# A change to a kernel

A Trainium2 kernel in raw Bass. Each change is traced through the code before it is run; then its result is given, and at the end why.

## The inputs

From the reference program:

~~~python
D_MODEL = 1024
BATCH = 1
SEQ = 256
DEPTH = 1
MIX_WIDTH = D_MODEL
MLA_WIDTH = MIX_WIDTH // 2
RET_WIDTH = MIX_WIDTH - MLA_WIDTH
MLA_HEADS = 4
MLA_NOPE_DIM = 128
MLA_ROPE_DIM = 64
MLA_QK_DIM = MLA_NOPE_DIM + MLA_ROPE_DIM
MLA_V_DIM = MLA_WIDTH // MLA_HEADS
MLA_Q_RANK = 256
MLA_KV_RANK = 128
Q_BLOCK = 128
RET_HEADS = 4
RET_HEAD_DIM = RET_WIDTH // RET_HEADS
RET_CHUNK = 128
MEM_TOKENS = 256
CROSS_HEADS = 4
CROSS_HEAD_DIM = D_MODEL // CROSS_HEADS
N_GROUPS = 4
EXPERTS_PER_GROUP = 8
N_EXPERTS = N_GROUPS * EXPERTS_PER_GROUP
TOP_K = 2
EXPERT_FF = 256
ROPE_BASE = 10000.0
EPS = 1e-6
NEG_INF = -1e30
IN_SPLITS = (MLA_Q_RANK, MLA_KV_RANK, MLA_ROPE_DIM, RET_WIDTH, RET_WIDTH, RET_WIDTH, RET_WIDTH)
IN_COLS = sum(IN_SPLITS)
DEPTH_2 = 2
HEAD_DIM = 64
FOX_HEADS = 8
FOX_WIDTH = FOX_HEADS * HEAD_DIM
POOL_GROUPS = 4
POOL_WINDOWS = (2, 4, 8, 16)
POOL_WIDTH = D_MODEL - FOX_WIDTH
POOL_GROUP_DIM = POOL_WIDTH // POOL_GROUPS
RWKV_HEADS = D_MODEL // HEAD_DIM
def setup_inputs(seed=0):
    out = dict(first_inputs(seed))
    for name, value in second_inputs(seed + 1).items():
        if name != "x":
            out[name + "_2"] = value
    return out
def setup_inputs(seed=0):
    import zlib
    import numpy as np
    out = dict(_drawn_inputs(seed))
    spreads = {}
    factors = {'mla_q_norm_g': 7.082,
     'mla_kv_norm_g': 8.0,
     'mla_q_qk_g': 8.0,
     'mla_k_qk_g': 8.0,
     'ret_gn_g': 13.815,
     'cross_norm_g': 8.0,
     'mem_norm_g': 4.01,
     'cross_q_qk_g': 4.271,
     'cross_k_qk_g': 4.673,
     'hy_f_bias_2': 21.808,
     'hy_q_gain_2': 118.944,
     'hy_k_gain_2': 123.4,
     'rw_k_k_2': 200.0,
     'rw_ln_b_2': 200.0,
     'moe_norm_g': 8.0,
     'router_b_group': 8.0,
     'router_b_expert': 8.0,
     'ffn_norm_2': 3.246,
     'hy_pool_scale_2': 33.063,
     'rw_w0_2': 3.654,
     'rw_w1_2': 8.0,
     'rw_w2_2': 8.0,
     'rw_a0_2': 2.776,
     'rw_a1_2': 3.354,
     'rw_a2_2': 3.321,
     'rw_k_a_2': 20.662,
     'rw_r_k_2': 2.979,
     'rw_ln_w_2': 44.842}
    for name, (base, spread) in spreads.items():
        noise = np.random.default_rng([zlib.crc32(name.encode()), seed]).standard_normal(out[name].shape)
        drawn = base * np.exp(spread * noise) if base else spread * noise
        out[name] = __import__('jax').numpy.asarray(drawn.astype(out[name].dtype))
    for name, factor in factors.items():
        out[name] = (out[name] * factor).astype(out[name].dtype)
    return out
~~~

## The kernel

This version passes the check below. Parts that the changes do not touch are left out, as marked.

~~~python
import itertools
from contextlib import ExitStack
import numpy as np
import concourse.bass as bass
from concourse import mybir
F32 = mybir.dt.float32
R32 = mybir.dt.float32r
I32 = mybir.dt.int32
ALU = mybir.AluOpType
ACT = mybir.ActivationFunctionType
AX = mybir.AxisListType
P = 128
S = 256
T = S // P
D = 1024
KD = D // P
EPS = 1e-6
NEG = -1e30
QR, KVR, RD, RW = 256, 128, 64, 512
H, ND, VD = 4, 128, 128
QK = ND + RD
IN1 = QR + KVR + RD + 4 * RW
G, EPG, FF = 4, 8, 256
FH, HD, FW = 8, 64, 512
IN2 = 4 * FW + FH + FW
# ... lines 26 to 107 left out
def build(nc, out, phases="ABCDEFGO", **A):
    ctx = ExitStack()
    with ctx:
# ... lines 111 to 123 left out
        def sem(name):
            if name not in sems:
                sems[name] = ctx.enter_context(nc.semaphore(name))
            return sems[name]
        def dram2(name, i=0):
            return A[name][i]
# ... lines 130 to 136 left out
        full = {r: sem(f"full_{r}") for r in RINGS}
        moved = {r: sem(f"moved_{r}") for r in RINGS}
# ... lines 139 to 143 left out
        def fill(pe, ring, name):
            n, size = filled[ring], len(RINGS[ring])
            filled[ring] += 1
            jobs[name] = (ring, n)
            if n >= size:
                pe.wait_ge(moved[ring], moves(ring, n - size + 1))
            return RINGS[ring][n % size]
        def take(eng, ring, name):
            n = taken[ring]
            assert jobs[name] == (ring, n), (name, jobs[name], ring, n)
            taken[ring] += 1
            eng.wait_ge(full[ring], n + 1)
            return RINGS[ring][n % len(RINGS[ring])]
# ... lines 157 to 160 left out
        def await_moved(eng, *names):
            need = {}
            for name in names:
                ring, n = jobs[name]
                need[ring] = max(need.get(ring, 0), n + 1)
            for ring, n in need.items():
                eng.wait_ge(moved[ring], moves(ring, n))
        def drained(eng, *rings):
# ... lines 169 to 171 left out
        SLOT, SLOTS, MORE = 2048, 8, 9
        ring_w = sb_both("ring_w", SLOTS * SLOT)
        arrived = [sem(f"arrived_{i}") for i in range(SLOTS + MORE)]
        units = []
        unit_at = {}
        released = {}
        next_slot = [0]
# ... lines 179 to 181 left out
        def slot_view(slots, parts, kt, cols, as_rounded=False):
# ... lines 183 to 202 left out
        def unit(name, src, kt, cols, parts=P, slot=None, pieces=None):
            s = next_slot[0] if slot is None else slot
            next_slot[0] = (s + 1) % SLOTS
            views[name] = (s,), parts, kt, cols
            place(name, (s,), [(src, None)] if pieces is None else pieces(unit_view_at(name)))
# ... lines 208 to 211 left out
        def weights(pe, name, last_job=None):
            n = unit_at[name]
            _, _, slots, value = units[n]
            pe.wait_ge(arrived[slots[0]], value)
            if last_job is not None:
                released[n] = last_job
            return unit_view(name)
        def stream(sp, names):
            for name in names:
# ... lines 221 to 228 left out
                if name.startswith("w_ro."):
                    await_moved(sp, "HT1.0.1")
                    step = ("0.0", "0.4", "1.0", "1.4").index(name[5:])
                    if step:
                        peek(sp, f"dY{step - 1}.1.1")
                if (slots[0] >= SLOTS and name != "late_const") or name.startswith("f1"):
                    late = fence.get(name.split(".")[0], ()) if slots[0] < 15 else ("ro.1",)
                    if name.startswith("f1") and slots[0] in slot_fence:
                        late = (slot_fence[slots[0]],)
                    for job in late:
                        ring, k = jobs[job if job in jobs else "cols"]
# ... lines 240 to 252 stand in the diff
            starts = list(range(first_col, n_cols, 512))
            early = 2 if second is not None else 0
            order = [(c, 0) for c in starts[:early]] + [(c, 1) for c in starts[:early]]
            order += [(c, t) for c in starts[early:] for t in range(T)]
            for c, t in order:
# ... lines 258 to 261 left out
                w_ = min(512, n_cols - c)
                step = max(1, min(kt, SLOT // w_))
# ... lines 264 to 269 left out
                mm.then_inc(full[rings[t]], 1)
# ... lines 271 to 289 left out
        X = sb("X", [P, T, D])
        const = sb_both("const", CONSTANTS.shape[1])
        cols = sb("cols", [P, P + 2 + KD])
# ... lines 293 to 300 left out
        def C(name):
            a, b = CONST[name]
            return const[:, a:b]
        ident = C("ident")
        def col(name, n, i=0):
            return cols[:, COL[name] + i:COL[name] + i + n]
# ... lines 307 to 319 left out
        def bc(ap, n, axis):
            v = ap.unsqueeze(axis)
            shape = list(v.shape)
            shape[axis] = n
            return v.to_broadcast(shape)
        hT = view(0, KD, S)
        mixT = view(2048, KD, S)
        xn = view(4096, T, D)
        sq = xn
# ... lines 329 to 332 left out
        def norm_act(act, u, src, xn=xn, sq=sq, dst_stat=0, ready=None, by_row=False):
            for t in range(T):
# ... lines 335 to 339 left out
                to, x_ = xn[:, t], src[:, t]
                if by_row:
                    to, x_ = to.rearrange("q (k p) -> q p k", k=KD), x_.rearrange("q (p k) -> q p k", k=KD)
                nc.scalar.activation(to, x_, ACT.Copy,
                                     scale=stat[:, dst_stat + 2 + t:dst_stat + 3 + t]).then_inc(sem(f"xn_{u}"), 1)
# ... lines 345 to 352 left out
        def norm_pe(pe, u, xn=xn, tiles=range(T), ring="D"):
# ... lines 354 to 376 left out
        def norm_linear(pe, u, name, n_cols, rings, first=True, between=None):
# ... lines 378 to 383 left out
            linear(pe, name, hT, n_cols, rings, second=second, between=between)
        hT_high, hT_low = view_r(2048, KD, S), view_r(0, KD, S)
        def three_passes(out, lhsT, rhs, first, last):
            nc.tensor.matmul(out, lhsT[0], rhs[0], start=first, stop=False)
# ... lines 388 to 395 stand in the diff
            c, k0 = parts_of(name)[n]
            _, _, kt, w_ = views[f"{name}.{c}.{k0}"]
            return view_r(high_places[name][n % len(high_places[name])], kt, w_)
        def part_high_act(act, name, n):
            c, k0 = parts_of(name)[n]
            _, _, slots, value = units[unit_at[f"{name}.{c}.{k0}"]]
            act.wait_ge(arrived[slots[0]], value)
            if n >= len(high_places[name]):
                peek(act, f"{name}.{parts_of(name)[n - len(high_places[name])][0]}.1")
            nc.scalar.copy(part_high(name, n), unit_view(f"{name}.{c}.{k0}")).then_inc(sem("w_high"), 1)
        def part_low_dve(dve, name, n):
            c, k0 = parts_of(name)[n]
            whole = f"{name}.{c}.{k0}"
            dve.wait_ge(sem("w_high"), HIGHS_FROM[name] + n + 1)
            kt = views[whole][2]
            for p_ in (slice(0, kt // 2), slice(kt // 2, kt)):
                nc.vector.tensor_tensor(unit_view(whole, True)[:, p_], unit_view(whole)[:, p_],
                                        part_high(name, n)[:, p_].bitcast(F32), ALU.subtract).then_inc(sem("w_low"), 1)
        def norm_split_dve(dve, u, gain, t, gi=0, halves=range(2)):
            tok = slice(t * P, (t + 1) * P)
            for half in halves:
                h4 = slice(half * 4, half * 4 + 4)
                norm_half_dve(dve, u, gain, t, half, gi=gi)
                await_moved(dve, f"hT_{u}.{t}.{half}")
# ... lines 420 to 427 stand in the diff
            if not both_first:
                keep_running(pe, 3)
# ... lines 430 to 435 stand in the diff
                    if c_ != c:
                        continue
                    whole = f"{name}.{c}.{k0}"
                    _, _, kt, w_ = views[whole]
                    released[unit_at[whole]] = f"{name}.{c}.1"
                    high, low = part_high(name, n), unit_view(whole, True)
                    for k in range(k0, k0 + kt):
                        if (k - k0) % (kt // 2) == 0 and t == 0:
                            pe.wait_ge(sem("w_low"), COUNT_FROM[name] + 2 * n + 1 + (k - k0) // (kt // 2))
                        if k % 4 == 0:
                            pe.wait_ge(sem("x_low"), COUNT_FROM[u] + 2 * t + k // 4 + 1)
                        mm = three_passes(ps[:, 0:w_], (hT_high[:, k, tok], hT_low[:, k, tok]),
                                          (high[:, k - k0], low[:, k - k0]), k == 0, k == KD - 1)
                mm.then_inc(full[rings[t]], 1)
        rows_in = view(11264, P)
        n_const1, n_const2 = CONST["decay"][1], CONST["sel"][1]
        q_g, k_g, bias_e, bias_g, fbias = (rowsmall[:, 0:QK], rowsmall[:, QK:2 * QK], rowsmall[:, 384:416],
# ... lines 453 to 459 left out
        def start_sp(sp):
            sp.dma_start(const[:, 0:P], A["const_table"][:, 0:P]).then_inc(sem("ident_in"), 16)
            sp.dma_start(X[:, 0], A["x"][0, 0:P]).then_inc(sem("x_in"), 16)
            sp.dma_start(X[:, 1], A["x"][0, P:S]).then_inc(sem("x_in"), 16)
# ... lines 464 to 469 left out
        def small_sp(sp):
            for dst, name in ((q_g, "mla_q_qk_g"), (k_g, "mla_k_qk_g"), (bias_e, "router_b_expert"),
                              (bias_g, "router_b_group"), (fbias, "hy_f_bias_2")):
                sp.dma_start(dst, A[name].to_broadcast([P, dst.shape[1]])).then_inc(sem("rowsmall_in"), 16)
            for i, name in enumerate(("hy_q_gain_2", "hy_k_gain_2")):
                for half in range(2):
                    sp.dma_start(cols[half * HD:(half + 1) * HD, P + i:P + i + 1],
                                 A[name][0].unsqueeze(1)).then_inc(sem("gain2_in"), 16)
# ... lines 478 to 487 left out
        def start_pe(pe):
# ... lines 489 to 491 left out
            nc.tensor.transpose(ps[:, 0:NROWS], rows_in[0:NROWS, :], ident[0:NROWS, 0:NROWS]).then_inc(full["D"], 1)
        def start_dve(dve):
            ps = take(dve, "D", "cols")
            nc.vector.tensor_copy(cols[:, 0:NROWS], ps[:, 0:NROWS]).then_inc(moved["D"], 1)
# ... lines 496 to 522 left out
        def rope(eng, ve, link, x, n, half, t, scratch, step, done=None):
# ... lines 524 to 554 left out
        if "A" in phases:
            linear_units("w_in", dram2("w_in"), IN1)
            unit("w_uq", A["mla_w_uq"][0].rearrange("(k p) n -> p k n", p=P), 2, H * QK)
            unit("w_ukv", A["mla_w_ukv"][0].rearrange("(k p) n -> p k n", p=P), 1, H * 2 * P)
            if "B" in phases:
# ... lines 560 to 566 stand in the diff
                pe.wait_ge(sem("cn"), 2 * (t + 1))
                ps = fill(pe, "D", f"cT.{t}")
                for k in range(3):
                    mm = nc.tensor.transpose(ps[:, k * P:(k + 1) * P], cn[:, t, k * P:(k + 1) * P], ident)
# ... lines 571 to 573 left out
            for c, w_ in ((0, 512), (1, 256)):
                for t in range(T):
# ... lines 576 to 579 left out
                    mm.then_inc(full["AD"[t]], 1)
            for c in range(2):
                for t in range(T):
                    ps = fill(pe, "AD"[t], f"ukv.{c}.{t}")
                    nc.tensor.matmul(ps[:, :], cT[:, 2, t * P:(t + 1) * P], ukv[:, 0, c * 512:(c + 1) * 512],
                                     start=True, stop=True).then_inc(full["AD"[t]], 1)
# ... lines 586 to 589 left out
            for j in range(2):
                for hp in range(2):
# ... lines 592 to 596 left out
                    mm.then_inc(full["AD"[hp]], 1)
                for hp in range(2):
# ... lines 599 to 603 left out
                    mm.then_inc(full["AD"[hp]], 1)
            await_moved(pe, "ropeT.1.0", "ropeT.1.1")
            pe.wait_ge(sem("zeros"), 1)
# ... lines 607 to 672 left out
            out_linear(pe, "w_out", mixT, lambda t: await_moved(pe, f"roT.{t}"), lambda: norm_pe(pe, "b", tiles=(0,)))
        def copy_chunk_act(act, name, dst):
            ps = take(act, "A", name)
            nc.scalar.copy(dst, ps[:, 0:dst.shape[1]] if len(dst.shape) == 2 else
                           ps[:, 0:dst.shape[1] * dst.shape[2]].rearrange("p (a b) -> p a b", a=dst.shape[1])
                           ).then_inc(moved["A"], 1)
        def copy_chunk_dve(dve, name, dst):
            ps = take(dve, "D", name)
            nc.vector.tensor_copy(dst, ps[:, 0:dst.shape[1]] if len(dst.shape) == 2 else
                                  ps[:, 0:dst.shape[1] * dst.shape[2]].rearrange("p (a b) -> p a b", a=dst.shape[1])
                                  ).then_inc(moved["D"], 1)
        def mixA_act(act):
# ... lines 685 to 687 left out
            for c in range(5):
                w_ = min(512, IN1 - c * 512)
# ... lines 690 to 693 left out
                if c == 1:
                    part_high_act(act, "w_in", 4)
                    part_high_act(act, "w_in", 5)
                    await_moved(act, "w_in.0.0", "w_in.0.1")
# ... lines 698 to 707 left out
            await_moved(act, "w_in.4.0", "w_in.4.1")
            rg = proj[:, :, O["rg"]:O["rg"] + RW]
            nc.scalar.activation(rg, rg, ACT.Silu).then_inc(sem("gate"), 1)
            for c, w_ in ((0, 512), (1, 256)):
                ps = take(act, "A", f"uq.{c}.0")
                nc.scalar.copy(qk[:, 0, 0].rearrange("p h d -> p (h d)")[:, c * 512:c * 512 + w_], ps[:, 0:w_]).then_inc(moved["A"], 1)
# ... lines 714 to 744 left out
        def mixA_pool(pool):
# ... lines 746 to 753 left out
            nc.gpsimd.memset(ropeT[RD:P], 0.0).then_inc(sem("zeros"), 1)
            pool.wait_ge(sem("zeros"), 1)
# ... lines 756 to 761 left out
        def mixA_dve(dve):
# ... lines 763 to 770 left out
            for c in range(5):
                w_ = min(512, IN1 - c * 512)
# ... lines 773 to 776 left out
                if c == 1:
                    dve.wait_ge(sem("rstd_lat"), 1)
                    await_moved(dve, "w_in.0.1")
# ... lines 780 to 786 left out
            for t in range(T):
                ps = take(dve, "D", f"cT.{t}")
                nc.vector.tensor_tensor(cT[:, :, t * P:(t + 1) * P], ps[:, 0:3 * P].rearrange("p (k n) -> p k n", k=3),
                                        bc(col("mla_q_norm_g", 3), P, 2), ALU.mult).then_inc(moved["D"], 1)
            for c, w_ in ((0, 512), (1, 256)):
                ps = take(dve, "D", f"uq.{c}.1")
                nc.vector.tensor_copy(qk[:, 1, 0].rearrange("p h d -> p (h d)")[:, c * 512:c * 512 + w_], ps[:, 0:w_]).then_inc(moved["D"], 1)
# ... lines 794 to 797 left out
                nc.vector.tensor_copy(val[:, 1, 2 * c:2 * c + 2], v[:, :, ND:]).then_inc(moved["D"], 1)
# ... lines 799 to 801 left out
            for t in range(T):
                q_ = qk[:, t].rearrange("p j h d -> p (j h) d")
                s_ = scr[:, 0:8 * QK].rearrange("p (a b) -> p a b", a=8)
# ... lines 805 to 810 left out
            dve.wait_ge(sem("rowsmall_in"), 80)
# ... lines 812 to 830 left out
                    nc.vector.tensor_copy(dst[0:n, j, 2:4], ps[0:n, :].rearrange("p (a b) -> p a b", a=2)).then_inc(moved["D"], 1)
# ... lines 832 to 852 left out
                nc.vector.tensor_copy(ro[:, t].rearrange("p h d -> p (h d)"), ps[:, :]).then_inc(moved["D"], 1)
# ... lines 854 to 904 left out
        def heads_act(act, u, src, n, at, tiles, sq=sq):
            w_ = src.shape[2] // n
# ... lines 907 to 958 left out
        def cross_act(act):
# ... lines 960 to 965 left out
            for t in range(T):
                for hp in range(2):
                    ps = take(act, "A", f"cscore.{t}.{hp}")
                    act.wait_ge(sem("cnmax"), 2 * t + hp + 1)
                    for i in range(2):
                        n = 4 * t + 2 * hp + i
                        e = nc.scalar.activation(csc[:, 2 * hp + i, t], ps[:, i * S:(i + 1) * S], ACT.Exp,
                                                 bias=stat[:, 224 + n:225 + n], accum_out=stat[:, 232 + n:233 + n])
# ... lines 974 to 1140 left out
                released[unit_at[f"moe.gu.{q}.{i}.{j}"]] = f"moe.gu.{q}" if i else (sem("gate_half"), q + 1)
# ... lines 1142 to 1310 left out
        def moe_dve(dve):
# ... lines 1312 to 1317 left out
                V.tensor_copy(logit[:, t], ps[:, 0:36]).then_inc(moved["D"], 1)
# ... lines 1319 to 1368 left out
            V.tensor_copy(place_of, by_tile).then_inc(moved["D"], 1)
            ps = take(dve, "D", "count")
            V.tensor_copy(count, ps[:, 0:NE]).then_inc(moved["D"], 1)
# ... lines 1372 to 1390 left out
            def add_scatter(q):
                for t in range(T):
                    for c in range(2):
                        ps = take(dve, "Z", f"x.{q}.{c}.{t}")
                        V.tensor_tensor(X[:, t, c * 512:(c + 1) * 512], X[:, t, c * 512:(c + 1) * 512], ps[:, :],
                                        ALU.add).then_inc(moved["Z"], 1)
# ... lines 1397 to 1465 left out
        def split(high, low, value, done):
            links["dve"](nc.vector.tensor_copy(high, value))
            return nc.vector.tensor_tensor(low, value, high.bitcast(F32), ALU.subtract).then_inc(done, 1)
        def add_swiglu(ph, u, layer, after, fenced, gu_slots=GU_SLOTS, d_slots=D_SLOTS):
# ... lines 1470 to 1485 left out
            def cut(dve, piece_no):
# ... lines 1487 to 1490 left out
                if piece == 0:
                    _, _, slots, value = units[unit_at[f"{u}.{'d' if kind == 2 else 'gu'}.{c}"]]
                    dve.wait_ge(arrived[slots[0]], value)
# ... lines 1494 to 1502 left out
                s_ = slice(piece * k, (piece + 1) * k)
                split(h[:, s_], low_slot(j)[:, s_], low_slot(j, False)[:, s_], sem(f"cut_{u}"))
# ... lines 1505 to 1526 left out
            def down3_pe(pe, i, banks):
                c, t = i // T, i % T
                released[unit_at[f"{u}.d.{c}"]] = (sem(f"down_{u}"), T * c + T)
# ... lines 1530 to 1607 left out
        fproj = view(6144, T, IN2)
        fqz = view(11280, FH, S)
        fkT = view(13328, FH // 2, S)
        fsc = view(14352, FH, 3 * P)
        fprT = view(17424, FH, 3 * P)
        gateT = view(4096, FH // 2, S)
        logf = work[:, 26064:26096].rearrange("p (a b) -> p a b", a=4)
        cum = work[:, 26096:26112].rearrange("p (a b) -> p a b", a=2)
        ncumT = view(26112, S)
# ... lines 1617 to 1641 stand in the diff
            nc.tensor.matmul(ps[:, 0:FH], C("tri"), logf[:, 0], start=True, stop=True)
            nc.tensor.matmul(ps[:, FH:2 * FH], C("ones"), logf[:, 0], start=True, stop=False)
            nc.tensor.matmul(ps[:, FH:2 * FH], C("tri"), logf[:, 1], start=False, stop=True)
# ... lines 1645 to 1672 stand in the diff
                    for t, (lo, hi) in enumerate(((0, P), (P, 3 * P))):
                        nc.tensor.matmul(ps[:, lo:hi], fqz[:, h, t * P:(t + 1) * P], fkT[:, h // 2, 0:hi - lo],
                                         start=True, stop=False)
                        mm = nc.tensor.matmul(ps[:, lo:hi], C("sel")[:, h * P:(h + 1) * P], ncumT[:, 0:hi - lo],
                                              start=False, stop=True)
                    mm.then_inc(full["D"], 1)
            def pair_turned(p):
                pe.wait_ge(sem("fprob"), 2 * p + 2)
                for h in (2 * p, 2 * p + 1):
                    ps = fill(pe, "A", f"fprT.{h}")
                    for b in range(3):
                        mm = nc.tensor.transpose(ps[:, b * P:(b + 1) * P], fsc[:, h, b * P:(b + 1) * P], ident)
                    mm.then_inc(full["A"], 1)
            v = lambda t, h: fproj[:, t, 2 * FW + h * HD:2 * FW + (h + 1) * HD]
            def pair_outputs(p):
                ps = fill(pe, "D", f"foT.{p}")
                for i in range(2):
                    h, own = 2 * p + i, slice(i * HD, (i + 1) * HD)
                    await_moved(pe, f"fprT.{h}")
                    nc.tensor.matmul(ps[own, 0:S], v(0, h), fprT[:, h, 0:S], start=True, stop=False)
                    mm = nc.tensor.matmul(ps[own, P:S], v(1, h), fprT[:, h, S:3 * P], start=False, stop=True)
# ... lines 1694 to 1708 stand in the diff
            part_high_act(act, "w_fin", 0)
            def ready(t):
                if t:
                    peek(act, f"x.{NQ - 1}.1.1")
                    for n in (1, 2, 3):
                        part_high_act(act, "w_fin", n)
                await_moved(act, f"x.{NQ - 1}.1.{t}")
# ... lines 1716 to 1735 stand in the diff
                nc.scalar.activation(gateT[:, :, t * P:(t + 1) * P], ps[:, :].rearrange("p (k n) -> p k n", k=4),
                                     ACT.Sigmoid).then_inc(moved["A"], 1)
            def pair_turned_act(p):
                for h in (2 * p, 2 * p + 1):
                    copy_chunk_act(act, f"fprT.{h}", fprT[:, h])
            for p in range(FH // 2):
                act.wait_ge(sem("fnmax"), p + 1)
                for h in (2 * p, 2 * p + 1):
# ... lines 1744 to 1750 stand in the diff
            norm_pool(pool, "d")
            await_moved(pool, "w_fin.0.0", "w_fin.0.1")
            nc.gpsimd.memset(fqz[HD:P, 0::2, :], 0.0).then_inc(sem("zeros"), 1)
            pool.wait_ge(sem("zeros"), 2)
            nc.gpsimd.memset(fqz[0:HD, 1::2, :], 0.0).then_inc(sem("zeros"), 1)
            pool.wait_ge(sem("zeros"), 3)
            nc.gpsimd.memset(ncumT, 0.0).then_inc(sem("zeros"), 1)
            pool.wait_ge(sem("zeros"), 4)
            for t in range(T):
                pool.wait_ge(sem("fss"), t + 1)
# ... lines 1761 to 1763 left out
                nc.gpsimd.tensor_tensor(fst[:, 2 + t], fst[:, 2 + t], neghalf[:, 0:16], ALU.pow).then_inc(sem("frstd"), 1)
        def fox_dve(dve):
            L, V = links["dve"], nc.vector
            part_low_dve(dve, "w_fin", 0)
            norm_split_dve(dve, "d", "mix_norm_2", 0)
            part_low_dve(dve, "w_fin", 1)
            part_low_dve(dve, "w_fin", 2)
# ... lines 1771 to 1821 stand in the diff
                    ps = take(dve, "D", f"fscore.{h}")
                    for t, (lo, hi) in enumerate(((0, P), (P, 3 * P))):
                        last = V.scalar_tensor_tensor(fsc[:, h, lo:hi], ps[:, lo:hi], cum[:, t, h:h + 1], C("cmask")[:, lo:hi],
                                                      ALU.add, ALU.add)
                    last.then_inc(moved["D"], 1)
                await_moved(dve, f"fscore.{2 * p + 1}")
                L(V.tensor_reduce(fst[:, 4, pair], fsc[:, pair, 0:P], AX.X, ALU.max, negate=True))
                V.tensor_reduce(fst[:, 5, pair], fsc[:, pair, P:], AX.X, ALU.max, negate=True).then_inc(sem("fnmax"), 1)
            def pair_probs_dve(p):
                pair = slice(2 * p, 2 * p + 2)
                dve.wait_ge(sem("fexp"), 4 * p + 4)
                L(V.reciprocal(fst[:, 6:8, pair], fst[:, 6:8, pair]))
                for t, (lo, hi) in enumerate(((0, P), (P, 3 * P))):
                    V.tensor_tensor(fsc[:, pair, lo:hi], fsc[:, pair, lo:hi], bc(fst[:, 6 + t, pair], hi - lo, 2),
                                    ALU.mult).then_inc(sem("fprob"), 1)
            def pair_gated_dve(p):
# ... lines 1838 to 1853 stand in the diff
        pe_fns.append(("D", fox_pe)); act_fns.append(("D", fox_act))
        pool_fns.append(("D", fox_pool)); dve_fns.append(("D", fox_dve))
        add_swiglu("E", "f0", 0, lambda act: after_residual(act, "w_out2"), ("fmixed.1", "foT.3"),
# ... lines 1857 to 1863 left out
        s_ = view(16384, T, D)
# ... lines 1865 to 1914 left out
        HIGH_OF = {2: 7, 3: 4, 0: 5, 1: 6}
# ... lines 1916 to 1921 left out
        def w_high(name, c, k0):
            slot = HIGH_OF[units[unit_at[f"{name}.{c}.{k0}"]][2][0]]
# ... lines 1924 to 1926 left out
        def high_act(act, name, c, k0):
            _, _, slots, value = units[unit_at[f"{name}.{c}.{k0}"]]
            act.wait_ge(arrived[slots[0]], value)
# ... lines 1930 to 1932 left out
        def low_dve(dve, name, c, k0):
            dve.wait_ge(sem("w_high"), w_count(name, c, k0) - COUNT_FROM["w_rk"] + HIGHS_FROM["w_rk"])
            whole = f"{name}.{c}.{k0}"
            nc.vector.tensor_tensor(unit_view(whole, True), unit_view(whole), w_high(name, c, k0).bitcast(F32),
                                    ALU.subtract).then_inc(sem("w_low"), 1)
        def key_linear(pe, name, rings, x_ready, second=None):
            order = [(0, 0), (1, 0), (0, 1), (1, 1)] if second is not None else [(0, 0), (0, 1), (1, 0), (1, 1)]
            for c, t in order:
# ... lines 1941 to 1953 left out
                mm.then_inc(full[rings[t]], 1)
# ... lines 1955 to 1957 left out
        def rwkv_pe(pe):
# ... lines 1959 to 1961 left out
            key_linear(pe, "w_rk", "AD", lambda t, half: pe.wait_ge(sem("x_low"), COUNT_FROM["f"] + 2 * t + half + 1),
                       second=lambda: norm_pe(pe, "f", tiles=(1,)))
            def low(i, name, m, job):
                if name == "g1":
                    w1 = weights(pe, name, job)
                else:
                    n = unit_at["lora"]
                    pe.wait_ge(arrived[12], units[n][3])
# ... lines 1970 to 1989 left out
            key_linear(pe, "w_rr", "AD", lambda t, half: pe.wait_ge(sem("x_low"), COUNT_FROM["f"] + 5))
# ... lines 1991 to 2006 left out
            key_linear(pe, "w_rv", "AA", lambda t, half: pe.wait_ge(sem("x_low"), COUNT_FROM["f"] + 6))
# ... lines 2008 to 2273 left out
        def rwkv_dve(dve):
# ... lines 2275 to 2329 left out
            V.tensor_copy(fraw.rearrange("p q t c -> p (q t c)"), ps[:, 0:64]).then_inc(moved["D"], 1)
# ... lines 2331 to 2383 left out
            for c in range(2):
                ps = take(dve, "D", f"w_ro.{c}.0")
                x_ = X[:, 0, c * 512:(c + 1) * 512]
                V.tensor_tensor(x_, x_, ps[:, :], ALU.add).then_inc(moved["D"], 1)
            turn_output_dve(dve, 1)
            early_cuts["G"](dve)
            for c in range(2):
# ... lines 2391 to 2393 left out
                x_ = X[:, 1, c * 512:(c + 1) * 512]
                V.tensor_tensor(x_, x_, ps[:, :], ALU.add).then_inc(moved["D"], 1)
# ... lines 2396 to 2425 left out
                    V.tensor_tensor(Xi[:, h8], Xi[:, h8], eight(ps), ALU.add).then_inc(moved["D"], 1)
                ps = take(dve, "D", f"dY{lv}.{t}.{half}")
                V.tensor_tensor(Yi[t][:, h8], Yi[t][:, h8], eight(ps), ALU.add).then_inc(moved["D"], 1)
# ... lines 2429 to 2436 left out
                    V.tensor_copy(WZ[:, c, q4, HD:], v[:, :, HD:]).then_inc(moved["D"], 1)
# ... lines 2438 to 2453 left out
                V.tensor_tensor(y, y, ps[w, :].rearrange("p (q d) -> p q d", q=NP_), ALU.add).then_inc(moved["D"], 1)
# ... lines 2455 to 2575 left out
~~~

## The check

Each version is built for the chip and then run in the instruction-level simulator with its race detector on. The run must end, and the outputs must be finite and agree with the reference within bounds. A version can fail by a data race, a semaphore race, a deadlock, NaN or inf, wrong values, a read of memory that it has not written, or a refusal by the build. The simulator fills memory that was never written with NaN and refuses most reads of bytes that still belong to an earlier tile. The race detector takes semaphore waits and drains, with what follows from them, as order. Queue order serves between TensorE's matmuls and transposes, except in the row-tile case below; on another engine it does not order a compute instruction's write after an earlier compute instruction's read, whatever the distance. It also counts as data races, when nothing orders them, two engines on one PSUM bank and 32-partition quadrant, reads included; two matmuls from different row tiles of one tiling mode into one bank and quadrant; and two Pool instructions in which different Q7 cores both read or both write the same 16 partitions, the cores being counted from each operand's start partition. A wait on an engine's compute instruction covers its earlier compute instructions. Most reads of SBUF or PSUM bytes last written under another tensor's name are refused, padding included.

## Change 1, to the kernel above

~~~diff
--- before.py
+++ after.py
@@ -240,13 +240,13 @@
                         sp.wait_ge(full[ring], k + 1)
                 for src, dst in pieces:
                     sp.dma_start(unit_view(name) if dst is None else dst, src).then_inc(arrived[slots[0]], 16)
-        def linear_units(name, w, n_cols, k=D):
+        def linear_units(name, w, n_cols, k=D, width=512):
             kt = k // P
-            for c in range(0, n_cols, 512):
-                w_ = min(512, n_cols - c)
-                step = max(1, min(kt, SLOT // w_))
+            for c in range(0, n_cols, width):
+                w_ = min(width, n_cols - c)
+                step = max(1, min(kt // 2, SLOT // w_))
                 for k0 in range(0, kt, step):
-                    unit(f"{name}.{c // 512}.{k0}",
+                    unit(f"{name}.{c // width}.{k0}",
                          w[k0 * P:(k0 + step) * P, c:c + w_].rearrange("(k p) n -> p k n", p=P), step, w_)
         def linear(pe, name, lhsT, n_cols, rings, k=D, second=None, between=None, first_col=0):
             kt = k // P
@@ -388,8 +388,8 @@
             nc.tensor.matmul(out, lhsT[0], rhs[1], start=False, stop=False)
             return nc.tensor.matmul(out, lhsT[1], rhs[0], start=False, stop=last)
         high_places = {"w_in": (16768, 18816, 22400, 24448), "w_fin": (20480, 22528, 14336, 16384, 18432)}
-        COUNT_FROM = {"w_in": 0, "w_fin": 20, "w_rk": 42, "a": 0, "d": 4, "f": 8}
-        HIGHS_FROM = {"w_in": 0, "w_fin": 10, "w_rk": 21}
+        COUNT_FROM = {"w_in": 0, "w_fin": 20, "w_rk": 44, "a": 0, "d": 4, "f": 8}
+        HIGHS_FROM = {"w_in": 0, "w_fin": 10, "w_rk": 22}
         def parts_of(name):
             return [tuple(int(v) for v in whole.split(".")[1:]) for whole in unit_at if whole.startswith(name + ".")]
         def part_high(name, n):
@@ -420,8 +420,8 @@
                 links["dve"](nc.vector.tensor_copy(hT_high[:, h4, tok], hT[:, h4, tok]))
                 nc.vector.tensor_tensor(hT_low[:, h4, tok], hT[:, h4, tok], hT_high[:, h4, tok].bitcast(F32),
                                         ALU.subtract).then_inc(sem("x_low"), 1)
-        def rounded_linear(pe, u, name, n_cols, rings, both_first):
-            starts = range((n_cols + 511) // 512)
+        def rounded_linear(pe, u, name, rings, both_first, ahead_of={}):
+            starts = range(parts_of(name)[-1][0] + 1)
             if not both_first:
                 keep_running(pe, 2)
             norm_pe(pe, u, tiles=range(T) if both_first else (0,))
@@ -430,6 +430,8 @@
             for c, t in [(0, 0), (1, 0), (0, 1), (1, 1)] + [(c, t) for c in starts[2:] for t in range(T)]:
                 if (c, t) == (1, 0) and not both_first:
                     norm_pe(pe, u, tiles=(1,))
+                if (c, t) in ahead_of:
+                    ahead_of[c, t]()
                 tok = slice(t * P, (t + 1) * P)
                 ps = fill(pe, rings[t], f"{name}.{c}.{t}")
                 for n, (c_, k0) in enumerate(parts_of(name)):
@@ -560,7 +562,7 @@
                 linear_units("w_kv", dram2("cross_w_kv"), 2 * D)
             linear_units("w_out", dram2("w_out"), D)
         def mixA_pe(pe):
-            rounded_linear(pe, "a", "w_in", IN1, "AD", True)
+            rounded_linear(pe, "a", "w_in", "AD", True)
             if "B" in phases:
                 norm_pe(pe, "m", memx)
             for t in range(T):
@@ -1617,25 +1619,30 @@
         fst = view(26368, 8, 16)
         pooledT = view(5120, 2, 2 * S)
         OG, OF, OU = 3 * FW, 4 * FW, 4 * FW + FH
+        FC = IN2 // 6
         if "D" in phases:
-            linear_units("w_fin", dram2("hy_w_in_2"), IN2)
+            linear_units("w_fin", dram2("hy_w_in_2"), IN2, width=FC)
             place("late_const", (15, 16), [(A["const_table"][:, n_const1:n_const2], const[:, n_const1:n_const2])])
-            unit("pool_w", A["hy_pool_w_2"][0].rearrange("g c d -> c g d"), 4, P)
+            unit("pool_w", A["hy_pool_w_2"][0].rearrange("g c d -> c g d"), 4, P, slot=4)
+            next_slot[0] = 0
             linear_units("w_out2", dram2("hy_w_out_2"), D)
         def fox_pe(pe):
-            rounded_linear(pe, "d", "w_fin", IN2, "AD", False)
+            def turn_qk():
+                for t in range(T):
+                    for j in range(2):
+                        pe.wait_ge(sem("fqk"), T * t + j + 1)
+                        ps = fill(pe, "D", f"fT.{j}.{t}")
+                        for k in range(4):
+                            mm = nc.tensor.transpose(ps[:, k * P:(k + 1) * P],
+                                                     fproj[:, t, j * FW + k * P:j * FW + (k + 1) * P], ident)
+                        mm.then_inc(full["D"], 1)
+            rounded_linear(pe, "d", "w_fin", "AD", False, {(5, 0): turn_qk})
             pe.wait_ge(sem("const2_in"), 16)
-            await_moved(pe, "w_fin.5.0", "w_fin.5.1")
             pe.wait_ge(arrived[15], units[unit_at["late_const"]][3])
-            W = lambda g, b: C("pool")[:, (3 * g + b) * P:(3 * g + b + 1) * P]
-            for gp in range(2):
-                ps = fill(pe, "A", f"pooled.{gp}")
-                for g in (2 * gp, 2 * gp + 1):
-                    u = lambda t: fproj[:, t, OU + g * P:OU + (g + 1) * P]
-                    o = (g % 2) * S
-                    nc.tensor.matmul(ps[:, o:o + P], u(0), W(g, 0), start=True, stop=True)
-                    nc.tensor.matmul(ps[:, o + P:o + S], u(0), W(g, 1), start=True, stop=False)
-                    mm = nc.tensor.matmul(ps[:, o + P:o + S], u(1), W(g, 2), start=False, stop=True)
+            for t in range(T):
+                ps = fill(pe, "A", f"ogT.{t}")
+                for k in range(4):
+                    mm = nc.tensor.transpose(ps[:, k * P:(k + 1) * P], fproj[:, t, OG + k * P:OG + (k + 1) * P], ident)
                 mm.then_inc(full["A"], 1)
             pe.wait_ge(sem("absz"), 2)
             ps = fill(pe, "D", "cum")
@@ -1645,28 +1652,28 @@
             nc.tensor.matmul(ps[0:FH, P:2 * P], logf[:, 0], C("tri"), start=True, stop=True)
             nc.tensor.matmul(ps[0:FH, 2 * P:3 * P], logf[:, 0], C("ones"), start=True, stop=False)
             nc.tensor.matmul(ps[0:FH, 2 * P:3 * P], logf[:, 1], C("tri"), start=False, stop=True).then_inc(full["D"], 1)
-            await_moved(pe, "pooled.1")
-            pw = weights(pe, "pool_w", "fmixed.1")
-            for gp in range(2):
-                ps = fill(pe, "D", f"fmixed.{gp}")
-                for g in range(2):
-                    mm = nc.tensor.matmul(ps[:, g * S:(g + 1) * S], pw[:, 2 * gp + g, :],
-                                          pooledT[:, gp, g * S:(g + 1) * S], start=True, stop=True)
-                mm.then_inc(full["D"], 1)
-            for t in range(T):
-                for j in range(2):
-                    pe.wait_ge(sem("fqk"), T * t + j + 1)
-                    ps = fill(pe, "D", f"fT.{j}.{t}")
-                    for k in range(4):
-                        mm = nc.tensor.transpose(ps[:, k * P:(k + 1) * P],
-                                                 fproj[:, t, j * FW + k * P:j * FW + (k + 1) * P], ident)
+            def pooled():
+                await_moved(pe, "w_fin.5.0", "w_fin.5.1")
+                W = lambda g, b: C("pool")[:, (3 * g + b) * P:(3 * g + b + 1) * P]
+                for gp in range(2):
+                    ps = fill(pe, "A", f"pooled.{gp}")
+                    for g in (2 * gp, 2 * gp + 1):
+                        u = lambda t: fproj[:, t, OU + g * P:OU + (g + 1) * P]
+                        o = (g % 2) * S
+                        nc.tensor.matmul(ps[:, o:o + P], u(0), W(g, 0), start=True, stop=True)
+                        nc.tensor.matmul(ps[:, o + P:o + S], u(0), W(g, 1), start=True, stop=False)
+                        mm = nc.tensor.matmul(ps[:, o + P:o + S], u(1), W(g, 2), start=False, stop=True)
+                    mm.then_inc(full["A"], 1)
+            def mixed():
+                await_moved(pe, "pooled.1")
+                pw = weights(pe, "pool_w", "fmixed.1")
+                for gp in range(2):
+                    ps = fill(pe, "D", f"fmixed.{gp}")
+                    for g in range(2):
+                        mm = nc.tensor.matmul(ps[:, g * S:(g + 1) * S], pw[:, 2 * gp + g, :],
+                                              pooledT[:, gp, g * S:(g + 1) * S], start=True, stop=True)
                     mm.then_inc(full["D"], 1)
-            for t in range(T):
-                ps = fill(pe, "A", f"ogT.{t}")
-                for k in range(4):
-                    mm = nc.tensor.transpose(ps[:, k * P:(k + 1) * P], fproj[:, t, OG + k * P:OG + (k + 1) * P], ident)
-                mm.then_inc(full["A"], 1)
-            await_moved(pe, "fT.1.1")
+            await_moved(pe, "fT.1.1", "cum")
             def pair_scores(p):
                 for h in (2 * p, 2 * p + 1):
                     ps = fill(pe, "D", f"fscore.{h}")
@@ -1694,15 +1701,18 @@
                 mm.then_inc(full["D"], 1)
             pair_scores(0)
             pair_scores(1)
+            pooled()
+            pair_scores(2)
             pair_turned(0)
-            pair_scores(2)
+            pair_scores(3)
             pair_outputs(0)
             pair_turned(1)
-            pair_scores(3)
-            for p in range(1, 4):
-                pair_outputs(p)
-                if p < 3:
-                    pair_turned(p + 1)
+            pair_outputs(1)
+            mixed()
+            pair_turned(2)
+            pair_outputs(2)
+            pair_turned(3)
+            pair_outputs(3)
             await_moved(pe, "fmixed.1")
             out_linear(pe, "w_out2", mixT, lambda t: await_moved(pe, "foT.3"), lambda: norm_pe(pe, "f0", tiles=(0,)))
         def fox_act(act):
@@ -1716,20 +1726,14 @@
             norm_act(act, "d", X, ready=ready)
             part_high_act(act, "w_fin", 4)
             for c in range(6):
-                w_ = min(512, IN2 - c * 512)
-                copy_chunk_act(act, f"w_fin.{c}.0", fproj[:, 0, c * 512:c * 512 + w_])
-                if c == 1:
-                    for n in (5, 6, 7):
-                        part_high_act(act, "w_fin", n)
-                if c == 2:
-                    for n in (8, 9, 10):
-                        part_high_act(act, "w_fin", n)
-            act.wait_ge(sem("absz"), 1)
-            nc.scalar.activation(logf[:, 2:4], logf[:, 2:4], ACT.Exp, scale=-1.0).then_inc(sem("lnz"), 1)
-            act.wait_ge(sem("lnz"), 1)
-            nc.scalar.activation(logf[:, 2:4], logf[:, 2:4], ACT.Ln, bias=1.0).then_inc(sem("lnz"), 1)
-            for gp in range(2):
-                copy_chunk_act(act, f"pooled.{gp}", pooledT[:, gp])
+                copy_chunk_act(act, f"w_fin.{c}.0", fproj[:, 0, c * FC:(c + 1) * FC])
+                for n in {1: (5, 6, 7), 2: (8, 9), 3: (10, 11)}.get(c, ()):
+                    part_high_act(act, "w_fin", n)
+                if c == 4:
+                    act.wait_ge(sem("absz"), 1)
+                    nc.scalar.activation(logf[:, 2:4], logf[:, 2:4], ACT.Exp, scale=-1.0).then_inc(sem("lnz"), 1)
+                    act.wait_ge(sem("lnz"), 1)
+                    nc.scalar.activation(logf[:, 2:4], logf[:, 2:4], ACT.Ln, bias=1.0).then_inc(sem("lnz"), 1)
             act.wait_ge(sem("fss"), T)
             for t in range(T):
                 ps = take(act, "A", f"ogT.{t}")
@@ -1744,7 +1748,10 @@
                     for t, (lo, hi) in enumerate(((0, P), (P, 3 * P))):
                         nc.scalar.activation(fsc[:, h, lo:hi], fsc[:, h, lo:hi], ACT.Exp, bias=fst[:, 4 + t, h:h + 1],
                                              accum_out=fst[:, 6 + t, h:h + 1]).then_inc(sem("fexp"), 1)
-                if p:
+                if p == 0:
+                    for gp in range(2):
+                        copy_chunk_act(act, f"pooled.{gp}", pooledT[:, gp])
+                else:
                     pair_turned_act(p - 1)
             pair_turned_act(FH // 2 - 1)
         def fox_pool(pool):
@@ -1771,51 +1778,60 @@
             part_low_dve(dve, "w_fin", 3)
             norm_split_dve(dve, "d", "mix_norm_2", 1)
             part_low_dve(dve, "w_fin", 4)
+            def squares():
+                await_moved(dve, "w_fin.2.0", "w_fin.2.1")
+                for t in range(T):
+                    x_ = fproj[:, t, 0:2 * FW]
+                    L(V.tensor_tensor(sq[:, t], x_, x_, ALU.mult))
+                    V.reduce_sum(fst[:, t], sq[:, t].rearrange("p (h d) -> p h d", h=16), AX.X).then_inc(sem("fss"), 1)
+            def scale_qk():
+                for t in range(T):
+                    dve.wait_ge(sem("frstd"), t + 1)
+                    for j in range(2):
+                        v = fproj[:, t, j * FW:(j + 1) * FW].rearrange("p (h d) -> p h d", h=FH)
+                        V.tensor_tensor(v, v, bc(fst[:, 2 + t, j * FH:(j + 1) * FH], HD, 2), ALU.mult).then_inc(sem("fqk"), 1)
+            def forget():
+                await_moved(dve, "w_fin.4.0", "w_fin.4.1")
+                dve.wait_ge(sem("rowsmall_in"), 80)
+                L(V.tensor_tensor(logf[:, 0:2], fproj[:, :, OF:OF + FH], bc(fbias, T, 1), ALU.add))
+                L(V.scalar_tensor_tensor(logf[:, 2:4], logf[:, 0:2], -1.0, logf[:, 0:2], ALU.mult, ALU.max))
+                V.tensor_scalar(logf[:, 0:2], logf[:, 0:2], 0.0, None, ALU.min).then_inc(sem("absz"), 1)
+            def turned_qk():
+                dve.wait_ge(sem("zeros"), 4)
+                dve.wait_ge(sem("gain2_in"), 64)
+                for t in range(T):
+                    for j in range(2):
+                        ps = take(dve, "D", f"fT.{j}.{t}")
+                        v = ps[:, :].rearrange("p (k n) -> p k n", k=4)
+                        s_ = slice(t * P, (t + 1) * P)
+                        if j == 0:
+                            V.tensor_scalar(fqz[0:HD, 0::2, s_], v[0:HD], cols[0:HD, P:P + 1], None, ALU.mult)
+                            V.tensor_scalar(fqz[HD:, 1::2, s_], v[HD:], cols[HD:, P:P + 1], None, ALU.mult).then_inc(moved["D"], 1)
+                        else:
+                            V.tensor_scalar(fkT[:, :, s_], v, cols[:, P + 1:P + 2], None, ALU.mult).then_inc(moved["D"], 1)
             for c in range(6):
-                w_ = min(512, IN2 - c * 512)
-                copy_chunk_dve(dve, f"w_fin.{c}.1", fproj[:, 1, c * 512:c * 512 + w_])
-                for n in ((5,), (6, 7), (8, 9, 10))[c] if c < 3 else ():
+                copy_chunk_dve(dve, f"w_fin.{c}.1", fproj[:, 1, c * FC:(c + 1) * FC])
+                for n in ((5,), (6, 7), (8, 9), (10, 11))[c] if c < 4 else ():
                     part_low_dve(dve, "w_fin", n)
-                if c == 1:
-                    await_moved(dve, "w_fin.1.0", "w_fin.1.1")
-                    for t in range(T):
-                        x_ = fproj[:, t, 0:2 * FW]
-                        L(V.tensor_tensor(sq[:, t], x_, x_, ALU.mult))
-                        V.reduce_sum(fst[:, t], sq[:, t].rearrange("p (h d) -> p h d", h=16), AX.X).then_inc(sem("fss"), 1)
-            await_moved(dve, "w_fin.4.0", "w_fin.4.1")
-            dve.wait_ge(sem("rowsmall_in"), 80)
-            L(V.tensor_tensor(logf[:, 0:2], fproj[:, :, OF:OF + FH], bc(fbias, T, 1), ALU.add))
-            L(V.scalar_tensor_tensor(logf[:, 2:4], logf[:, 0:2], -1.0, logf[:, 0:2], ALU.mult, ALU.max))
-            V.tensor_scalar(logf[:, 0:2], logf[:, 0:2], 0.0, None, ALU.min).then_inc(sem("absz"), 1)
-            dve.wait_ge(sem("absz"), 1)
-            dve.wait_ge(sem("lnz"), 2)
-            V.tensor_tensor(logf[:, 0:2], logf[:, 0:2], logf[:, 2:4], ALU.subtract).then_inc(sem("absz"), 1)
-            for t in range(T):
-                dve.wait_ge(sem("frstd"), t + 1)
-                for j in range(2):
-                    v = fproj[:, t, j * FW:(j + 1) * FW].rearrange("p (h d) -> p h d", h=FH)
-                    V.tensor_tensor(v, v, bc(fst[:, 2 + t, j * FH:(j + 1) * FH], HD, 2), ALU.mult).then_inc(sem("fqk"), 1)
-            dve.wait_ge(sem("zeros"), 4)
+                if c == 2:
+                    squares()
+                if c == 3:
+                    scale_qk()
+                if c == 4:
+                    forget()
+                    turned_qk()
+                    dve.wait_ge(sem("absz"), 1)
+                    dve.wait_ge(sem("lnz"), 2)
+                    V.tensor_tensor(logf[:, 0:2], logf[:, 0:2], logf[:, 2:4], ALU.subtract).then_inc(sem("absz"), 1)
             ps = take(dve, "D", "cum")
             V.tensor_copy(cum, ps[:, 0:2 * FH].rearrange("p (a b) -> p a b", a=2))
             V.tensor_scalar(ncumT[0:FH], ps[0:FH, P:3 * P], -1.0, None, ALU.mult).then_inc(moved["D"], 1)
-            for gp in range(2):
-                ps = take(dve, "D", f"fmixed.{gp}")
-                V.tensor_tensor(mixT[:, 4 + 2 * gp:6 + 2 * gp], ps[:, :].rearrange("p (k n) -> p k n", k=2),
-                                bc(col("hy_pool_scale_2", 2, 2 * gp), S, 2), ALU.mult).then_inc(moved["D"], 1)
-            dve.wait_ge(sem("zeros"), 3)
-            dve.wait_ge(sem("gain2_in"), 64)
-            for t in range(T):
-                for j in range(2):
-                    ps = take(dve, "D", f"fT.{j}.{t}")
-                    v = ps[:, :].rearrange("p (k n) -> p k n", k=4)
-                    s_ = slice(t * P, (t + 1) * P)
-                    if j == 0:
-                        V.tensor_scalar(fqz[0:HD, 0::2, s_], v[0:HD], cols[0:HD, P:P + 1], None, ALU.mult)
-                        V.tensor_scalar(fqz[HD:, 1::2, s_], v[HD:], cols[HD:, P:P + 1], None, ALU.mult).then_inc(moved["D"], 1)
-                    else:
-                        V.tensor_scalar(fkT[:, :, s_], v, cols[:, P + 1:P + 2], None, ALU.mult).then_inc(moved["D"], 1)
             await_moved(dve, "cum")
+            def mixed_dve():
+                for gp in range(2):
+                    ps = take(dve, "D", f"fmixed.{gp}")
+                    V.tensor_tensor(mixT[:, 4 + 2 * gp:6 + 2 * gp], ps[:, :].rearrange("p (k n) -> p k n", k=2),
+                                    bc(col("hy_pool_scale_2", 2, 2 * gp), S, 2), ALU.mult).then_inc(moved["D"], 1)
             def pair_scores_dve(p):
                 pair = slice(2 * p, 2 * p + 2)
                 for h in (2 * p, 2 * p + 1):
@@ -1838,16 +1854,14 @@
                 ps = take(dve, "D", f"foT.{p}")
                 V.tensor_tensor(mixT[:, p, :], ps[:, 0:S], gateT[:, p, :], ALU.mult).then_inc(moved["D"], 1)
             pair_scores_dve(0)
-            pair_scores_dve(1)
-            pair_probs_dve(0)
-            pair_scores_dve(2)
-            pair_probs_dve(1)
+            for p in range(3):
+                pair_scores_dve(p + 1)
+                pair_probs_dve(p)
             await_moved(dve, "ogT.1")
             pair_gated_dve(0)
-            pair_scores_dve(3)
-            pair_probs_dve(2)
+            pair_probs_dve(3)
             pair_gated_dve(1)
-            pair_probs_dve(3)
+            mixed_dve()
             pair_gated_dve(2)
             pair_gated_dve(3)
             residual_dve(dve, "w_out2", lambda: first_input["E"](dve), lambda: early_cuts["E"](dve))
~~~

### Trace

1. Diff in order.
- `linear_units`: a `width` argument; step is now `min(kt // 2, SLOT // w_)`.
- `COUNT_FROM["w_rk"]` 42 to 44, `HIGHS_FROM["w_rk"]` 21 to 22.
- `rounded_linear`: chunk count comes from `parts_of`; `ahead_of` hook.
- `mixA_pe`: call adapted.
- Units: FC = 2568/6 = 428; `pool_w` in slot 4; `next_slot` set to 0.
- `fox_pe`: q/k transposes go before (5,0); ogT before cum; pooled and fmixed move among the head pairs.
- `fox_act`: highs regrouped, Exp/Ln at c == 4, pooled copies after pair 0.
- `fox_dve`: squares at c 2, scaling at 3, forget and turned q/k at 4; fmixed late.

2. Do the part counts agree? IN2 = 2048+8+512 = 2568, so six chunks of 428. 2048//428 = 4, step 4, two parts each, 12 parts. The old last chunk (8 wide) was one part, giving 11. `part_low_dve` increments twice per part: 20+24 = 44, and highs 10+12 = 22. Both constants match. w_in: 2496 columns, last width 448, step 4, still 10 parts. A part takes 4*428 = 1712 columns, inside a 2048 slot, and 428 fp32 fit one PSUM bank.

3. Could `linear` name parts differently from `linear_units`? It prints `min(kt, SLOT // w_)`. For the printed 512-wide chunks both give 4. Narrow chunks now go only through `rounded_linear`, which uses `parts_of`.

4. High places, five, n % 5. Part 5 peeks w_fin.0.1, 7 peeks 1.1, 8 peeks 1.1, 9 peeks 2.1, 10 peeks 2.1, 11 peeks 3.1. ACT makes 10 and 11 after copying w_fin.3.0; PE needs them only for chunk 5. DVE lows follow: 5 after chunk 0, 6-7 after 1, 8-9 after 2, 10-11 after 3. At c = 3 DVE waits for high 11, which needs w_fin.3.1 full, already taken by DVE. No cycle.

5. Slots. Before, `w_out2` began 12 units after w_fin; now 12 w_fin parts run and `next_slot` becomes 0. If w_fin starts at 4 (earlier placements are not all printed), w_out2 keeps slots 0 to 3 and pool_w takes slot 4 after part 8, released by "w_fin.4.1". SP then waits only on a job PE reaches without pool_w. `place` is left out; it receives the slot explicitly.

6. Ring D order. PE: w_fin.0.1 to 4.1, fT.0.0, fT.1.0, fT.0.1, fT.1.1, w_fin.5.1, cum, fscore.0-7, foT.0, foT.1, fmixed.0, fmixed.1, foT.2, foT.3. DVE: chunks 0-4, `turned_qk` in the same t, j order, chunk 5, cum, scores 0 to 3, gated 0, gated 1, mixed, gated 2, 3. Equal, so the `take` assert holds.

7. Ring A order. PE: w_fin.c.0, ogT.0-1, pooled.0-1, fprT.0-7. ACT: chunks, ogT, then pair 0 exponentials, pooled, `pair_turned_act(0)` at p = 1, and onward. Equal.

8. Squares read columns 0:1024, spanning chunks 0 to 2 (0:1284), after `await_moved(dve, "w_fin.2.0", "w_fin.2.1")`. sq is 4096:6144; gateT (4096:5120) and pooledT (5120:6144) are written by ACT after `act.wait_ge(sem("fss"), T)`. The in-place scaling is a DVE write after DVE reads; it waits frstd t+1, which Pool raises after waiting fss t+1, so the earlier reads are covered.

9. `turn_qk` waits fqk 1, 2, 3, 4 and reads columns 0:1024 of both token tiles. DVE had awaited the ACT copies before scaling, so both writers are covered.

10. `turned_qk` writes fqz 11280:13328 and fkT 13328:14352. Place 14336 overlaps the last 16 columns of fkT. It last holds part 7 (chunk 3); DVE has already taken w_fin.4.1, and PE matmuls finish in order, so its reads are over. The wait zeros 4 covers all Pool memsets, ncumT included; gain2_in 64 is kept.

11. Forget columns 2048:2056 lie in chunk 4 (1712:2140), awaited on both rings. ACT copies w_fin.4.0 before it waits absz 1, and DVE awaits that copy before raising absz. lnz 2 comes from ACT before chunk 5; DVE waits it after the fT work, which does not depend on lnz. No cycle.

12. The removed `await_moved(pe, "w_fin.5.0", "w_fin.5.1")` stood before all later reads. ogT now reads columns 1536:2048, in chunks 3 and 4. What orders the copies of chunk 4 before it? Chunk 3: w_low of parts 10 and 11 follows the DVE copy 3.1 and, through w_high, the ACT copy 3.0. Chunk 4: w_fin.5.1 is filled five D jobs after w_fin.4.1. `fill` waits for job n-size to be moved. With at most four banks in D, that is fT.0.0 or later, moved by DVE after the 4.1 copy and after `forget` awaited w_fin.4.0. So both are ordered through that wait. With five D banks, 4.0 would be open unless ring A were as short as two. RINGS is not printed; this stays conditional.

13. Other reads after the removed wait: cum reads logf, guarded by absz 2; turned q/k is guarded by fqk; pooled has the wait again, covering columns 2056:2568 in chunks 4 and 5. `pair_outputs` reads v (1024:1536) after pooled. The tri, ones, sel, cmask and pool constants follow `arrived[15]` and const2_in on PE; DVE reads cmask after a full fscore, hence after them.

14. Tail for deadlock. DVE scores(0) raises fnmax 1, ACT exponentiates to fexp 4, then waits pooled, which PE fills after fscore.3. DVE probs(0) needs only fexp 4. PE scores(2), turned(0) on fprob 2, scores(3), outputs(0) on fprT.1, moved by ACT at p = 1 after fnmax 2. DVE probs(1) and (2) need exponentials made before the matching transposes. Last: probs(3) needs fexp 16; ACT reaches p = 3 after fprT.3, which PE fills before outputs(1). fmixed needs pooled.1 moved and pool_w. Even a two-bank D advances, as PE fills fprT.3 before any fill that needs foT.0 moved.

15. fsc (14352:17424) and fprT (17424:20496) overlap the high places, part 10 at 20480 included. Their first writes follow full jobs issued after w_fin.5.1, so PE has finished reading. mixT overlaps hT_high; its writes follow foT.0. Every mixT column is written: 0-3 by gated, 4-7 by mixed, awaited through fmixed.1 and foT.3.

16. Weighing: counts, queue orders, regions and waits close. The riskiest access is the ogT read of chunk 4 without its own wait; the line that closes it is `pe.wait_ge(moved[ring], moves(ring, n - size + 1))` in the fill of w_fin.5.1, given a D ring of four banks or fewer. The remaining doubt is a data race there, or a hidden slot rule. The forecast is a pass.

Verdict before the run: it passes the check (chance of passing: 77 in 100).

### Result

The version passed the check. It also gave the right result on a Trainium2 chip.

## Why change 1 passed

A near version failed with a data race:

~~~text
RaceCondition: Single-core race (core 0)
READ(const) without proper synchronization with prior op WRITE(const) that updates arrived_15 to 112, but this READ only waited on arrived_15 >= 96. The prior op is SDMA packets on HWDGE queue of SP (qSPDynamicHW) engines 0,1,2,3,4,5,6,7,8,9,10,11,12,13,14,15 (#164 on engine 0).
Prior Instruction I-13503 :  SP DMACopy wait:S[gate_half]>=8 out=[dt.float32@const_set+2112:[[6156, 128], [1, 2560]]] in=[dt.float32@const_table_set+2112:[[6156, 128], [1, 2560]]] queue=qSPDynamicHW mode=Copy oob_is_err=True cce_op=AluOpType.bypass single_packet=False ant_dge_precooked=True  update:S[arrived_15]+=16
[cut]
~~~

From that version to this one:

~~~diff
--- before.py
+++ after.py
@@ -1639,4 +1639,5 @@
             rounded_linear(pe, "d", "w_fin", "AD", False, {(5, 0): turn_qk})
             pe.wait_ge(sem("const2_in"), 16)
+            pe.wait_ge(arrived[15], units[unit_at["late_const"]][3])
             for t in range(T):
                 ps = fill(pe, "A", f"ogT.{t}")
@@ -1654,5 +1655,4 @@
             def pooled():
                 await_moved(pe, "w_fin.5.0", "w_fin.5.1")
-                pe.wait_ge(arrived[15], units[unit_at["late_const"]][3])
                 W = lambda g, b: C("pool")[:, (3 * g + b) * P:(3 * g + b + 1) * P]
                 for gp in range(2):
~~~

The easiest place to break was the late constants. The transfer `place("late_const", (15, 16), ...)` writes `const[:, n_const1:n_const2]`, which ends at `CONST["sel"][1]`. The change moves the pooling block behind `pair_scores(1)`, yet `pe.wait_ge(arrived[15], units[unit_at["late_const"]][3])` stays before the `ogT` fills. It is therefore passed before the `cum` matmuls on `C("tri")` and `C("ones")` and the score matmuls on `C("sel")`. In `fox_dve`, DVE reads `C("cmask")` only after `take(dve, "D", f"fscore.{h}")`, hence behind the same wait.

In the near version the wait stood inside `pooled()`, called after `pair_scores(0)` and `pair_scores(1)`. The message names a write of 2560 columns from element 2112 that raises `arrived_15` to 112, and a read that had waited only for 96. The reading instruction is cut; it is likely a score matmul on `C("sel")`, which ran before the wait. The twelve 128-column pool matrices and the eight of `sel` make 1536 + 1024 = 2560 columns, exactly the width of the transfer, so `tri`, `ones` and `cmask` likely lie outside it. The deciding rule comes from the code and the message, and the Trainium skill's DMA page agrees: only the full completion count shows that a transfer's data has landed.

The moved `ogT` reads also hold: chunk 4 is covered through the `fill` wait of w_fin.5.1 if ring D has at most four banks, which is not printed.

The trace in hindsight. Step 13 decided it: it places the tri, ones, sel, cmask and pool reads after `arrived[15]`. The near version kept that order for the pool reads but lacked it for the first sel reads. Step 16 ranked the `ogT` read of chunk 4 as riskier, a different place from the near failure. Recounted: 12 parts, 24 low increments, 20+24 = 44, 10+12 = 22; peeks for parts 5 to 11; five D jobs from w_fin.4.1 to w_fin.5.1. Steps 5 and 12 rested on left-out lines: the starting slot of w_fin with `place`, and `RINGS`. The clean run settles that those reads are ordered in the checker, though not which ring size does it. The chip run gave the right result; the near version on a chip is not run.

To carry over. When a block that holds a wait on a DMA semaphore is moved later, list every other reader of the bytes that transfer writes, on all engines, and check that each still comes after a wait for that transfer's full count.
